# A change to a kernel

A Trainium2 kernel in Tile for eight cores. Each change is traced through the code before it is run; then its result is given, and at the end why.

## The inputs

From the reference program:

~~~python
D_MODEL = 1024
BATCH = 1
SEQ = 512
DEPTH = 1
SSM_EXPAND = 2
SSM_D_INNER = SSM_EXPAND * D_MODEL
SSM_HEAD_DIM = 64
SSM_N_HEADS = SSM_D_INNER // SSM_HEAD_DIM
SSM_N_GROUPS = 8
SSM_D_STATE = 128
SSM_CHUNK = 128
SSM_CONV_DIM = SSM_D_INNER + 2 * SSM_N_GROUPS * SSM_D_STATE
GDN_HEAD_K = 128
GDN_HEAD_V = 128
GDN_N_QK_HEADS = D_MODEL // GDN_HEAD_K
GDN_N_V_HEADS = 2 * GDN_N_QK_HEADS
GDN_KEY_DIM = GDN_N_QK_HEADS * GDN_HEAD_K
GDN_VAL_DIM = GDN_N_V_HEADS * GDN_HEAD_V
GDN_CHUNK = 64
GDN_CONV_DIM = 2 * GDN_KEY_DIM + GDN_VAL_DIM
CONV_K = 4
MLP_HIDDEN = 4 * D_MODEL
EPS = 1e-6
IN_SPLIT_SIZES = (SSM_D_INNER, SSM_CONV_DIM, SSM_N_HEADS, GDN_CONV_DIM, GDN_VAL_DIM,
                  GDN_N_V_HEADS, GDN_N_V_HEADS, D_MODEL, D_MODEL)
IN_PROJ_DIM = sum(IN_SPLIT_SIZES)
kernel_name = "hybrid_ssd_gdn_sandwich_adaln_block"
_first_inputs = setup_float32
_narrow_inputs = setup_float32
~~~

The reference program's inputs, by name, type and shape, before any split over the cores:

~~~text
x: bfloat16 [1, 512, 1024]
c: bfloat16 [1, 1024]
w_ada: bfloat16 [1, 1024, 6144]
b_ada: bfloat16 [1, 6144]
norm_mix_pre: bfloat16 [1, 1024]
norm_mix_post: bfloat16 [1, 1024]
w_in: bfloat16 [1, 1024, 14400]
ssm_conv_w: bfloat16 [1, 4, 4096]
ssm_conv_b: bfloat16 [1, 4096]
ssm_dt_bias: bfloat16 [1, 32]
ssm_A_log: bfloat16 [1, 32]
ssm_D: bfloat16 [1, 32]
ssm_norm_w: bfloat16 [1, 2048]
gdn_conv_w: bfloat16 [1, 4, 4096]
gdn_dt_bias: bfloat16 [1, 16]
gdn_A_log: bfloat16 [1, 16]
gdn_norm_w: bfloat16 [1, 128]
w_ssm_up: bfloat16 [1, 2048, 1024]
w_gdn_up: bfloat16 [1, 2048, 1024]
w_out: bfloat16 [1, 1024, 1024]
norm_mlp_pre: bfloat16 [1, 1024]
norm_mlp_post: bfloat16 [1, 1024]
w_mlp_up: bfloat16 [1, 1024, 4096]
w_mlp_down: bfloat16 [1, 4096, 1024]
~~~

## The kernel

This version passes the check below.

~~~python
import numpy as np
import ml_dtypes
import concourse.bass as bass
from concourse import mybir
BF = mybir.dt.bfloat16
F32 = mybir.dt.float32
U8 = mybir.dt.uint8
ACT = mybir.ActivationFunctionType
ALU = mybir.AluOpType
GROUPS = [list(range(8))]
EPS = 1e-6
S8 = ("core_a", "core_b", "hbm")
O_Z, O_X, O_B, O_C, O_DT = 0, 2048, 4096, 5120, 6144
O_Q, O_K, O_V, O_ZG, O_BG, O_AG, O_GS, O_GG = 6176, 7200, 8224, 10272, 12320, 12336, 12352, 13376
def input_shard_spec():
    return {
        "ssm_dt_bias": (None, S8), "ssm_A_log": (None, S8), "ssm_D": (None, S8),
        "gdn_dt_bias": (None, S8), "gdn_A_log": (None, S8), "ssm_norm_w": (None, S8),
        "w_mlp_up": (None, None, S8), "w_mlp_down": (None, S8, None),
    }
def _consts():
    i = np.arange(128)
    k, s = i[:, None], i[None, :]
    ident = (k == s)
    upper = (k <= s)
    lower = (k > s)
    ones = np.ones((128, 128))
    nstrict = -(k > s).astype(np.float32)
    em = np.zeros((128, 4, 2, 128))
    for r in range(8):
        for a in range(16):
            for t in range(4):
                for h in range(2):
                    em[r * 16 + a, t, h, h * 64 + t * 16 + a] = 1
    cb = np.concatenate([m.astype(np.float32) for m in (ident, upper, lower, ones, nstrict)] + [em.reshape(128, 1024)], 1)
    msk = np.zeros((128, 14, 128), np.uint8)
    for l in range(7):
        b = 1 << l
        m = ((k // b) % 2 == 1) & (s // b == k // b - 1)
        msk[:, 2 * l] = m
        msk[:, 2 * l + 1] = m.T
    pair = ((k % 64) == (s % 64)).astype(np.float32)
    half = np.zeros((128, 2, 128), np.float32)
    half[:, 0, :64] = 1
    half[:, 1, 64:] = 1
    cf = np.concatenate([ident.astype(np.float32), pair, half.reshape(128, 256)], 1).astype(np.float32)
    return cb.astype(ml_dtypes.bfloat16), msk.reshape(128, 14 * 128), cf
def kernel(tc, ins, outs):
    nc = tc.nc
    V, A, P, T = nc.vector, nc.scalar, nc.gpsimd, nc.tensor
    PW = nc.gpsimd
    out = outs[0]
    cb_np, msk_np, cf_np = _consts()
    cb_d = nc.inline_tensor(cb_np, name="cst_bf")
    mk_d = nc.inline_tensor(msk_np, name="cst_u8")
    cf_d = nc.inline_tensor(cf_np, name="cst_f32")
    pid = nc.sync.partition_id()
    pidg = nc.gpsimd.partition_id()
    with tc.sbuf_pool(name="ar", bufs=1) as AR, tc.sbuf_pool(name="w", bufs=1) as W, tc.sbuf_pool(name="sm", bufs=2) as SM, \
            tc.psum_pool(name="pa", bufs=3) as PA, tc.psum_pool(name="pb", bufs=3) as PB, tc.psum_pool(name="pc", bufs=2) as PC:
        S0 = 68 * 1024 + 256
        def at(off_kb, shape, dt, name):
            return AR.tile(shape, dt, name=name, offset=int(off_kb * 1024))
        def sat(off_kb, shape, dt, name):
            return AR.tile(shape, dt, name=name, offset=S0 + int(off_kb * 1024))
        def psa(dt=F32, n=512):
            return PA.tile([128, n], dt, name="psa", tag="psa")
        def psc(dt=F32, n=512):
            return PC.tile([128, n], dt, name="psc", tag="psc")
        def psb(dt=F32, n=512):
            return PB.tile([128, n], dt, name="psb", tag="psb")
        ctiny = W.tile([128, 8], F32, name="ctiny")
        V.memset(ctiny[:, 0:1], EPS)
        V.memset(ctiny[:, 1:2], 1.0)
        V.memset(ctiny[:, 2:6], -0.5)
        V.memset(ctiny[:, 6:7], EPS * EPS * 128)
        c_eps, c_one, c_mh, c_ee = ctiny[:, 0:1], ctiny[:, 1:2], ctiny[:, 2:6], ctiny[:, 6:7]
        xt = [at(12 + 2 * t, [128, 1024], BF, f"xt{t}") for t in range(4)]
        cT = W.tile([128, 8], BF, name="cT")
        wada = at(0, [128, 8, 3, 256], BF, "wada")
        bT = W.tile([128, 3, 2], BF, name="bT")
        mpre = W.tile([128, 8], BF, name="mpre")
        pida = nc.scalar.partition_id()
        def ada_load(j):
            nc.sync.dma_start(out=wada[:, :, j, :],
                              in_=ins["w_ada"][0][:, bass.ds(pid * 256 + j * 2048, 256)].rearrange("(k p) c -> p k c", p=128))
        def bada_load(j):
            nc.scalar.dma_start(out=bT[:, j, :], in_=ins["b_ada"][0, bass.ds(pida * 256 + j * 2048, 256)].rearrange("(h p) -> p h", p=128))
        nc.sync.dma_start(out=cT[:], in_=ins["c"][0].rearrange("(k p) -> p k", p=128))
        bada_load(0)
        cb = W.tile([128, cb_np.shape[1]], BF, name="cb")
        nc.scalar.dma_start(out=cb[:, 0:640], in_=cb_d[:, 0:640])
        nc.scalar.dma_start(out=mpre[:], in_=ins["norm_mix_pre"][0].rearrange("(k p) -> p k", p=128))
        A.preload_act_table_set("natural_log_exp_and_others")
        ada_load(0)
        for t in range(4):
            nc.sync.dma_start(out=xt[t][:], in_=ins["x"][0, t * 128:(t + 1) * 128, :])
        cf = W.tile([128, cf_np.shape[1]], F32, name="cf")
        ident, upper, lower, ones, nstrict = [cb[:, i * 128:(i + 1) * 128] for i in range(5)]
        em = cb[:, 640:1664].rearrange("p (i h m) -> p i h m", i=4, h=2)
        identf, pair = cf[:, 0:128], cf[:, 128:256]
        half = cf[:, 256:512].rearrange("p (h m) -> p h m", h=2)
        crow = W.tile([128, 128], BF, name="crow")
        rows = W.tile([128, 128], BF, name="rows")
        V.memset(crow[:], 0.0)
        P.memset(rows[:], 0.0)
        R_SCW, R_GCW, R_SCB = 0, 16, 32
        R_MPOST, R_LPRE, R_LPOST, R_SNW, R_GNW = 0, 8, 16, 24, 26
        scw, gcw = ins["ssm_conv_w"][0], ins["gdn_conv_w"][0]
        def two(src, n):
            return src.rearrange("t (b c) -> t b c", b=2)[:, :, bass.ds(pidg * n, n)]
        for r, n, src in (
                (R_GCW, 8, two(gcw[:, 0:2048], 128)),
                (R_GCW + 8, 8, gcw[:, bass.ds(pidg * 256 + 2048, 256)].rearrange("t (b c) -> t b c", b=2)),
                (R_SCW, 8, scw[:, bass.ds(pidg * 256, 256)].rearrange("t (b c) -> t b c", b=2)),
                (R_SCW + 8, 8, two(scw[:, 2048:4096], 128)),
                (R_SCB, 2, ins["ssm_conv_b"][0:1, bass.ds(pidg * 256, 256)].rearrange("o (a c) -> (o a) c", c=128)),
                (R_SCB + 2, 2, two(ins["ssm_conv_b"][0:1, 2048:4096], 128))):
            nc.gpsimd.dma_start(out=crow[r:r + n, :], in_=src)
        def conv_row(ti):
            return (R_SCW if ti < 4 else R_GCW) + ((ti % 4) // 2) * 8 + ti % 2
        vec = W.tile([128, 16], BF, name="vec")
        for off, n, nm in ((0, 2, "gdn_dt_bias"), (2, 4, "ssm_dt_bias"), (6, 2, "gdn_A_log"), (8, 4, "ssm_A_log")):
            nc.sync.dma_start(out=vec[:, off:off + n], in_=ins[nm][0:1, :].broadcast_to([128, n]))
        win = ins["w_in"][0]
        def wload(name, n, off, o):
            t = at(o, [128, 8, n], BF, name)
            nc.sync.dma_start(out=t[:], in_=win[:, bass.ds(pid * n + off, n)].rearrange("(k p) c -> p k c", p=128))
            return t
        wsm = at(20, [128, 8, 8], BF, "wsm")
        for o, n, off in ((0, 2, O_AG), (2, 4, O_DT), (6, 2, O_BG)):
            nc.sync.dma_start(out=wsm[:, :, o:o + n], in_=win[:, bass.ds(pid * n + off, n)].rearrange("(k p) c -> p k c", p=128))
        wk = wload("wk", 128, O_K, 20.25)
        wq = wload("wq", 128, O_Q, 22.25)
        wv = wload("wv", 256, O_V, 24.25)
        mk = W.tile([128, 14, 128], U8, name="mk")
        nc.sync.dma_start(out=mk[:], in_=mk_d[:, :].rearrange("p (a b) -> p a b", a=14))
        wB = wload("wB", 128, O_B, 28.25)
        wC = wload("wC", 128, O_C, 30.25)
        wx = wload("wx", 256, O_X, 32.25)
        nc.sync.dma_start(out=vec[:, 12:16], in_=ins["ssm_D"][0:1, :].broadcast_to([128, 4]))
        wz = wload("wz", 256, O_Z, 48)
        wzg = wload("wzg", 256, O_ZG, 52)
        ada_load(1)
        ada_load(2)
        wgs = wload("wgs", 128, O_GS, 56)
        wgg = wload("wgg", 128, O_GG, 58)
        nc.sync.dma_start(out=cb[:, 640:1664], in_=cb_d[:, 640:1664])
        nc.sync.dma_start(out=cf[:], in_=cf_d[:, :])
        xo = sat(22, [64, 1024], BF, "xo")
        nc.sync.dma_start(out=xo[:], in_=ins["x"][0, bass.ds(pid * 64, 64), :])
        for r, n, src in (
                (R_GNW, 1, ins["gdn_norm_w"][0:1, :]),
                (R_SNW, 2, ins["ssm_norm_w"][0].rearrange("(a c) -> a c", c=128)),
                (R_MPOST, 8, ins["norm_mix_post"][0].rearrange("(a c) -> a c", c=128)),
                (R_LPRE, 8, ins["norm_mlp_pre"][0].rearrange("(a c) -> a c", c=128)),
                (R_LPOST, 8, ins["norm_mlp_post"][0].rearrange("(a c) -> a c", c=128))):
            nc.sync.dma_start(out=rows[r:r + n, :], in_=src)
        wguB = W.tile([128, 8, 1024], BF, name="wguB")
        wguA = at(0, [128, 8, 1024], BF, "wguA")
        def wgu_load(t, q):
            for hf in range(2):
                nc.sync.dma_start(out=t[:, hf * 4:hf * 4 + 4, :], in_=ins["w_gdn_up"][0, q * 1024 + hf * 512:q * 1024 + hf * 512 + 512, :].rearrange("(k p) c -> p k c", p=128))
        wgu_load(wguB, 1)
        wguk = [wguA[:, k, :] for k in range(8)] + [wguB[:, k, :] for k in range(8)]
        def exchange(dst, src, stream=None, **kw):
            with tc.collective(replica_groups=GROUPS, shared_outs=[dst], sems=1, stream=stream) as cc:
                (recv,) = cc.sems
                inc = cc.remote_dma_broadcast_einops(dst, src, remote_sem=recv, **kw)
                cc.wait_inc(recv, inc, acquire=[dst])
        with tc.manual_schedule(engines={mybir.EngineType.PE, mybir.EngineType.Activation, mybir.EngineType.DVE, mybir.EngineType.Pool}):
            cs = SM.tile([128, 8], F32, name="cs")
            A.activation(cs[:], cT[:], ACT.Exp, scale=-1.0)
            V.tensor_scalar_add(cs[:], cs[:], 1.0)
            V.reciprocal(cs[:], cs[:])
            cact = SM.tile([128, 8], BF, name="cact")
            V.tensor_mul(cact[:], cs[:], cT[:])
            def mod_part(j0, n, name):
                ps = psb(F32, 8)
                for j in range(j0, j0 + n):
                    for hf in range(2):
                        c_ = (j - j0) * 2 + hf
                        for k in range(8):
                            T.matmul(ps[:, c_:c_ + 1], wada[:, k, j, hf * 128:hf * 128 + 128], cact[:, k:k + 1], start=k == 0, stop=k == 7)
                loc = W.tile([128, 2 * n], F32, name=name + "l")
                V.tensor_add(loc[:], ps[:, 0:2 * n], bT[:, j0:j0 + n, :].rearrange("p j h -> p (j h)"))
                full = W.tile([128, 8, 2 * n], F32, name=name)
                exchange(full[:], loc[:], repeat="R p f -> S p R f")
                return full
            hT = at(60, [128, 8, 512], BF, "hT")
            tps = [(psa if k < 2 else psc)(BF, 1024) for k in range(4)]
            xss = [SM.tile([128, 1], F32, name=f"ss{t}") for t in range(4)]
            xrs = [SM.tile([128, 1], F32, name=f"rs{t}") for t in range(4)]
            def x_sq(t):
                junk = sat(6 + 2 * t, [128, 1024], BF, f"junk{t}")
                if t % 2 == 0:
                    A.activation(junk[:], xt[t][:], ACT.Square, scale=1.0 / 32, accum_out=xss[t][:])
                else:
                    V.scalar_tensor_tensor(junk[:], xt[t][:], 1.0 / 1024, xt[t][:], ALU.mult, ALU.mult, accum_out=xss[t][:])
                P.tensor_scalar(xss[t][:], xss[t][:], EPS, 0.0, ALU.add, ALU.add)
                P.tensor_tensor(xrs[t][:], xss[t][:], c_mh[:, 0:1], ALU.pow)
            def x_tr(t):
                xn = sat(2 + 2 * (t % 2), [128, 1024], BF, f"xn{t}")
                V.tensor_scalar_mul(xn[:], xt[t][:], xrs[t][:])
                for k in range(8):
                    T.transpose(tps[k // 2][:, (k % 2) * 512 + t * 128:(k % 2) * 512 + t * 128 + 128], xn[:, k * 128:(k + 1) * 128], ident)
            modA = mod_part(0, 1, "modA")
            hps = psb()
            def heat(n):
                for _ in range(n):
                    T.matmul(hps[:], ident, cb[:, 0:512], start=True, stop=True)
            heat(8)
            x_sq(0)
            x_sq(1)
            x_sq(2)
            x_tr(0)
            x_sq(3)
            x_tr(1)
            x_tr(2)
            x_tr(3)
            heat(3)
            def bc(ap, n):
                return ap.unsqueeze(1).broadcast_to([128, n, ap.shape[-1]])
            eA = SM.tile([128, 6], F32, name="eA")
            A.activation(eA[:], vec[:, 6:12], ACT.Exp)
            sh1 = W.tile([128, 8], F32, name="sh1")
            S1 = W.tile([128, 8], F32, name="S1")
            V.scalar_tensor_tensor(S1[:], modA[:, 4:8, :].rearrange("p r h -> p (r h)"), 1.0, mpre[:], ALU.add, ALU.mult)
            V.tensor_copy(sh1[:], modA[:, 0:4, :].rearrange("p r h -> p (r h)"))
            def evict(k, act):
                src = tps[k // 2][:, (k % 2) * 512:(k % 2) * 512 + 512]
                if act:
                    A.activation(hT[:, k, :], src, ACT.Identity, bias=sh1[:, k:k + 1], scale=S1[:, k:k + 1])
                else:
                    V.tensor_scalar(hT[:, k, :], src, S1[:, k:k + 1], sh1[:, k:k + 1], ALU.mult, ALU.add)
            for k in (0, 1, 4):
                evict(k, True)
            for k in (2, 3, 6, 7, 5):
                evict(k, False)
            cr_ps = psb(BF, 128)
            T.transpose(cr_ps[:], crow[:], ident)
            cprm = W.tile([128, 128], BF, name="cprm")
            V.tensor_copy(cprm[:], cr_ps[:])
            cpb = W.tile([128, 4], F32, name="cpb")
            V.tensor_copy(cpb[:], cr_ps[:, R_SCB:R_SCB + 4])
            dg = at(36.25, [128, 8, 4, 128], BF, "dg")
            def mk_dg(ti, eng):
                r = conv_row(ti)
                cw = cprm[:, r:r + 8].rearrange("p (j b) -> p j b", b=2)[:, :, 0:1].broadcast_to([128, 4, 128])
                eng.tensor_tensor(dg[:, ti], bc(ident, 4), cw, ALU.mult)
            mk_dg(5, V)
            mk_dg(4, V)
            TT = sat(14, [128, 4, 2, 128], BF, "TT")
            RR = sat(16, [128, 4, 2, 128], BF, "RR")
            for g in range(2):
                V.tensor_copy(TT[:, 2 * g:2 * g + 2].rearrange("p c h l -> p (c h) l"), bc(ident, 4))
                V.tensor_copy(RR[:, 2 * g:2 * g + 2].rearrange("p c h l -> p (c h) l"), bc(ident, 4))
            def proj(wt, off):
                ps = psa()
                for i, k in enumerate((0, 2, 3, 1, 6, 7, 4, 5)):
                    T.matmul(ps[:], wt[:, k, off:off + 128], hT[:, k, :], start=i == 0, stop=i == 7)
                return ps
            coff = {"kT": 18, "qT": 19, "vT0": 20, "vT1": 21, "kn": 22, "qn": 23, "BT": 28, "CT": 29, "xT0": 30, "xT1": 31}
            def conv_in(ps, ti):
                ci = SM.tile([128, 516], BF, name="ci", bufs=3)
                V.memset(ci[:, 0:4], 0.0)
                if ti >= 4:
                    V.tensor_copy(ci[:, 4:516], ps[:])
                else:
                    A.copy(ci[:, 4:516], ps[:])
                return ci
            def conv_mm(ci, ti, name):
                p2 = psa()
                for j in range(4):
                    T.matmul(p2[:], dg[:, ti, j, :], ci[:, j + 1:j + 513], start=j == 0, stop=j == 3)
                return p2
            def conv_out(p2, ti, name):
                o = sat(coff[name], [128, 512], BF, name)
                if ti < 4:
                    A.activation(o[:], p2[:], ACT.Silu, bias=cpb[:, ti:ti + 1])
                else:
                    A.activation(o[:], p2[:], ACT.Silu)
                return o
            def conv(wt, off, ti, name):
                return conv_out(conv_mm(conv_in(proj(wt, off), ti), ti, name), ti, name)
            pk = proj(wk, 0)
            sps = psb()
            for c in range(4):
                for k in range(8):
                    T.matmul(sps[:, c * 8:c * 8 + 8], hT[:, k, c * 128:(c + 1) * 128], wsm[:, k, :], start=k == 0, stop=k == 7)
            pq = proj(wq, 0)
            sv = sps[:, 0:32].rearrange("p (c e) -> p c e", e=8)
            raw = SM.tile([128, 4, 6], F32, name="raw")
            V.tensor_tensor(raw[:], sv[:, :, 0:6], bc(vec[:, 0:6], 4), ALU.add)
            ax = SM.tile([128, 4, 6], F32, name="ax")
            V.scalar_tensor_tensor(ax[:], raw[:], -1.0, raw[:], ALU.mult, ALU.max)
            A.activation(ax[:], ax[:], ACT.Exp, scale=-1.0)
            A.activation(ax[:], ax[:], ACT.Ln, bias=c_one)
            sp = W.tile([128, 4, 6], F32, name="sp")
            V.scalar_tensor_tensor(sp[:], raw[:], 0.0, ax[:], ALU.max, ALU.add)
            av = W.tile([128, 4, 6], F32, name="av")
            V.scalar_tensor_tensor(av[:], sp[:], -1.0, bc(eA[:], 4), ALU.mult, ALU.mult)
            beta = W.tile([128, 4, 2], F32, name="beta")
            A.activation(beta[:], sv[:, :, 6:8], ACT.Exp, scale=-1.0)
            V.tensor_scalar_add(beta[:], beta[:], 1.0)
            V.reciprocal(beta[:], beta[:])
            avb = W.tile([128, 24], BF, name="avb")
            V.tensor_copy(avb[:, 0:8].rearrange("p (c h) -> p c h", h=2), av[:, :, 0:2])
            V.tensor_copy(avb[:, 8:24].rearrange("p (c h) -> p c h", h=4), av[:, :, 2:6])
            wps = psb()
            T.matmul(wps[:, 0:24], lower, avb[:], start=True, stop=True)
            T.matmul(wps[:, 24:48], upper, avb[:], start=True, stop=True)
            wsE = W.tile([128, 48], F32, name="wsE")
            A.activation(wsE[:], wps[:, 0:48], ACT.Exp)
            wsG, wsS = wsE[:, 0:8].rearrange("p (c h) -> p c h", h=2), wsE[:, 8:24].rearrange("p (c h) -> p c h", h=4)
            ecG = wsE[:, 24:32].rearrange("p (c h) -> p c h", h=2)
            ck = conv_in(pk, 5)
            DTg = sat(40, [128, 4, 2, 128], BF, "DTg")
            EBg = sat(42, [128, 4, 2, 128], BF, "EBg")
            DTs = sat(44, [128, 4, 4, 128], BF, "DTs")
            EBs = sat(48, [128, 4, 4, 128], BF, "EBs")
            DN = sat(0, [128, 4, 2, 128], BF, "DN")
            def masked(eng, t, mask, lo):
                eng.tensor_tensor(t[:], bc(mask, 8), avb[:, lo:lo + 8].unsqueeze(2).broadcast_to([128, 8, 128]), ALU.mult)
                return t
            def decay(dst, st, src, q, pool=psb):
                d = pool()
                T.matmul(d[:], st, src[:, q * 4:q * 4 + 4, :].rearrange("p a l -> p (a l)"), start=True, stop=True)
                A.activation(dst, d[:], ACT.Exp)
            fl = lambda t, c, n: t[:, c:c + n].rearrange("p c h l -> p (c h l)")
            aU = masked(V, sat(32, [128, 8, 128], BF, "aU"), upper, 0)
            aL = masked(P, sat(34, [128, 8, 128], BF, "aL"), lower, 0)
            mk_dg(6, P)
            mk_dg(7, P)
            p2k = conv_mm(ck, 5, "kT")
            cq = conv_in(pq, 4)
            p2q = conv_mm(cq, 4, "qT")
            pv0 = proj(wv, 0)
            kT = conv_out(p2k, 5, "kT")
            qT = conv_out(p2q, 4, "qT")
            def tok_sumsq(src, name):
                sq = SM.tile([128, 512], BF, name="sq")
                V.tensor_mul(sq[:], src[:], src[:])
                ps = psb(F32, 4)
                for c in range(4):
                    T.matmul(ps[:, c:c + 1], sq[:, c * 128:(c + 1) * 128], ones[:, 0:1], start=True, stop=True)
                o = W.tile([128, 4], F32, name=name)
                V.tensor_scalar_add(o[:], ps[:], EPS)
                return o
            ksq = tok_sumsq(kT, "ksq")
            rk2 = W.tile([128, 4], F32, name="rk2")
            V.reciprocal(rk2[:], ksq[:])
            rk1 = W.tile([128, 4], F32, name="rk1")
            P.tensor_tensor(rk1[:], ksq[:], c_mh, ALU.pow)
            def e2(ap):
                return ap.unsqueeze(2).broadcast_to([128, 4, 2])
            bk2 = W.tile([128, 4, 2], F32, name="bk2")
            V.tensor_tensor(bk2[:], beta[:], e2(rk2[:]), ALU.mult)
            NA = sat(2, [128, 4, 2, 128], BF, "NA")
            AT = sat(4, [128, 4, 2, 128], BF, "AT")
            QE = sat(6, [128, 4, 2, 128], BF, "QE")
            VB = sat(8, [128, 4, 2, 128], BF, "VB")
            KBE = sat(10, [128, 4, 2, 128], BF, "KBE")
            KD = sat(12, [128, 4, 2, 128], BF, "KD")
            def b2(ap, n=2):
                return ap.unsqueeze(1).broadcast_to([128, n, 128])
            def dmm(st, src, q, pool):
                d = pool()
                T.matmul(d[:], st, src[:, q * 4:q * 4 + 4, :].rearrange("p a l -> p (a l)"), start=True, stop=True)
                return d
            dN = [dmm(upper, aL, q, psb) for q in range(2)]
            for q in range(2):
                A.activation(fl(DN, 2 * q, 2), dN[q][:], ACT.Exp)
            kk = psc()
            for c in range(4):
                T.matmul(kk[:, c * 128:(c + 1) * 128], kT[:, c * 128:(c + 1) * 128], kT[:, c * 128:(c + 1) * 128], start=True, stop=True)
            kkm = SM.tile([128, 4, 128], BF, name="kkm", bufs=1)
            V.tensor_tensor(kkm[:], kk[:].rearrange("p (c l) -> p c l", c=4), bc(nstrict, 4), ALU.mult)
            for c in range(4):
                for h in range(2):
                    V.scalar_tensor_tensor(NA[:, c, h, :], DN[:, c, h, :], bk2[:, c, h:h + 1], kkm[:, c, :], ALU.mult, ALU.mult)
            qk = psc()
            for c in range(4):
                T.matmul(qk[:, c * 128:(c + 1) * 128], kT[:, c * 128:(c + 1) * 128], qT[:, c * 128:(c + 1) * 128], start=True, stop=True)
            for q in range(2):
                decay(fl(DTg, 2 * q, 2), lower, aU, q)
            for q in range(2):
                decay(fl(EBg, 2 * q, 2), ones, aU, q)
            qkm = sat(36, [128, 4, 128], BF, "qkm")
            V.tensor_tensor(qkm[:], qk[:].rearrange("p (c l) -> p c l", c=4), bc(upper, 4), ALU.mult)
            be2 = W.tile([128, 4, 2], F32, name="be2")
            P.tensor_tensor(be2[:], bk2[:], ecG, ALU.mult)
            bv = W.tile([128, 4, 2], F32, name="bv")
            P.tensor_tensor(bv[:], beta[:], e2(rk1[:]), ALU.mult)
            Dc = W.tile([128, 2], F32, name="Dc")
            for i in range(2):
                for hh in range(2):
                    P.tensor_copy(Dc[hh * 64:hh * 64 + 64, i:i + 1], vec[hh * 64:hh * 64 + 64, 12 + 2 * i + hh:13 + 2 * i + hh])
        aUs = [masked(P, sat(28 + 2 * i, [128, 8, 128], BF, f"aUs{i}"), upper, 8 + 8 * i) for i in range(2)]
        for ti in (2, 3, 0, 1):
            mk_dg(ti, P)
        for j in (1, 2):
            bada_load(j)
        modB = mod_part(1, 2, "modB")
        wgu_load(wguA, 0)
        wup = W.tile([128, 8, 512], BF, name="wup")
        nc.sync.dma_start(out=wup[:], in_=ins["w_mlp_up"][0].rearrange("(k p) c -> p k c", p=128))
        prob = lambda t, g: t[:, 2 * g:2 * g + 2].rearrange("p c h l -> p (c h) l")
        for l in range(7):
            for g in range(2):
                n_, t_, r_ = prob(NA, g), prob(TT, g), prob(RR, g)
                p1 = psb()
                p1v = p1[:].rearrange("p (a l) -> p a l", a=4)
                if l == 0:
                    V.copy_predicated(t_, b2(mk[:, 0, :], 4), n_)
                    for q in range(4):
                        T.matmul(p1v[:, q, :], n_[:, q, :], ident, start=True, stop=True)
                    V.copy_predicated(r_, b2(mk[:, 1, :], 4), p1v)
                    continue
                for q in range(4):
                    T.matmul(p1v[:, q, :], n_[:, q, :], r_[:, q, :], start=True, stop=True)
                pp = SM.tile([128, 4, 128], BF, name="pp")
                A.activation(pp[:], p1v, ACT.Copy)
                p2 = psb()
                p2v = p2[:].rearrange("p (a l) -> p a l", a=4)
                for q in range(4):
                    T.matmul(p2v[:, q, :], t_[:, q, :], pp[:, q, :], start=True, stop=True)
                if l < 6:
                    p3 = psb()
                    p3v = p3[:].rearrange("p (a l) -> p a l", a=4)
                    for q in range(4):
                        T.matmul(p3v[:, q, :], pp[:, q, :], t_[:, q, :], start=True, stop=True)
                V.copy_predicated(r_, b2(mk[:, 2 * l + 1, :], 4), p2v)
                if l < 6:
                    V.copy_predicated(t_, b2(mk[:, 2 * l, :], 4), p3v)
        qsq = tok_sumsq(qT, "qsq")
        V.tensor_scalar_mul(qsq[:], qsq[:], EPS * 128)
        with tc.manual_schedule(engines={mybir.EngineType.Activation}):
            for c in range(4):
                decay(fl(DTs, c, 1), lower, aUs[c // 2], c % 2, psc)
                decay(fl(EBs, c, 1), ones, aUs[c // 2], c % 2, psc)
            pv1 = proj(wv, 128)
            vT = [conv_out(conv_mm(conv_in(pv0, 6), 6, "vT0"), 6, "vT0")]
            vT.append(conv_out(conv_mm(conv_in(pv1, 7), 7, "vT1"), 7, "vT1"))
        for c in range(4):
            sl = slice(c * 128, (c + 1) * 128)
            V.tensor_tensor(AT[:, c], DTg[:, c], b2(qkm[:, c, :]), ALU.mult)
            tp = psc(BF, 384)
            T.transpose(tp[:, 0:128], kT[:, sl], ident)
            T.transpose(tp[:, 128:256], vT[0][:, sl], ident)
            T.transpose(tp[:, 256:384], vT[1][:, sl], ident)
            for h in range(2):
                if c > 0:
                    A.activation(KBE[:, c, h, :], tp[:, 0:128], ACT.Copy, scale=be2[:, c, h:h + 1])
                if c < 3:
                    A.activation(KD[:, c, h, :], tp[:, 0:128], ACT.Copy, scale=wsG[:, c, h:h + 1])
                A.activation(VB[:, c, h, :], tp[:, 128 + h * 128:256 + h * 128], ACT.Copy, scale=bv[:, c, h:h + 1])
        for c in range(1, 4):
            P.tensor_tensor(QE[:, c], EBg[:, c], b2(qT[:, c * 128:(c + 1) * 128]), ALU.mult)
        ST = [[W.tile([128, 128], BF, name=f"ST{h}_{i}") for i in range(2)] for h in range(2)]
        oT = [sat(24 + h, [128, 512], BF, f"oT{h}") for h in range(2)]
        for c in range(4):
            for h in range(2):
                if c > 0:
                    wp = psb(F32, 128)
                    T.matmul(wp[:], KBE[:, c, h, :], RR[:, c, h, :], start=True, stop=True)
                    wT = SM.tile([128, 128], BF, name="wT")
                    A.mul(wT[:], wp[:], -1.0)
                vp = psb(F32, 128)
                T.matmul(vp[:], RR[:, c, h, :], VB[:, c, h, :], start=True, stop=c == 0)
                if c > 0:
                    T.matmul(vp[:], wT[:], ST[h][c % 2][:], start=False, stop=True)
                vn = SM.tile([128, 128], BF, name="vn")
                V.tensor_copy(vn[:], vp[:])
                op = psb(F32, 128)
                if c > 0:
                    T.matmul(op[:], ST[h][c % 2][:], QE[:, c, h, :], start=True, stop=False)
                T.matmul(op[:], vn[:], AT[:, c, h, :], start=c == 0, stop=True)
                A.copy(oT[h][:, c * 128:(c + 1) * 128], op[:])
                if c < 3:
                    sp_ = psb(F32, 128)
                    T.matmul(sp_[:], KD[:, c, h, :], vn[:], start=True, stop=True)
                    nxt = ST[h][(c + 1) % 2]
                    if c == 0:
                        V.tensor_copy(nxt[:], sp_[:])
                    else:
                        V.scalar_tensor_tensor(nxt[:], ST[h][c % 2][:], EBg[:, c, h, 127:128], sp_[:], ALU.mult, ALU.add)
        pr_ps = psb(BF, 128)
        T.transpose(pr_ps[:], rows[:], ident)
        prm = W.tile([128, 128], F32, name="prm")
        V.tensor_copy(prm[:], pr_ps[:])
        BT = conv(wB, 0, 2, "BT")
        CT = conv(wC, 0, 3, "CT")
        xT = [conv(wx, 128 * i, i, f"xT{i}") for i in range(2)]
        Sst = [W.tile([128, 4, 64], BF, name=f"Sst{i}") for i in range(2)]
        ecl = W.tile([128, 4, 4, 1], BF, name="ecl")
        P.tensor_copy(ecl[:], EBs[:, :, :, 127:128])
        xds, xws, Bss = [], [], []
        for c in range(4):
            sl = slice(c * 128, (c + 1) * 128)
            cps = psc(F32, 128)
            T.matmul(cps[:], BT[:, sl], CT[:, sl], start=True, stop=True)
            cbm = SM.tile([128, 128], BF, name="cbm")
            V.tensor_mul(cbm[:], cps[:], upper)
            V.tensor_tensor(DTs[:, c], DTs[:, c], b2(cbm[:], 4), ALU.mult)
            if c > 0:
                P.tensor_tensor(EBs[:, c], EBs[:, c], b2(CT[:, sl], 4), ALU.mult)
        for c in range(4):
            sl = slice(c * 128, (c + 1) * 128)
            tp = psc(BF, 384)
            T.transpose(tp[:, 0:128], xT[0][:, sl], ident)
            T.transpose(tp[:, 128:256], xT[1][:, sl], ident)
            T.transpose(tp[:, 256:384], BT[:, sl], ident)
            xd = SM.tile([128, 4, 64], BF, name="xd", bufs=4)
            V.tensor_tensor(xd[:], tp[:, 0:256].rearrange("p (h q) -> p h q", h=4),
                            sp[:, c, 2:6].unsqueeze(2).broadcast_to([128, 4, 64]), ALU.mult)
            xds.append(xd)
            if c < 3:
                xw = SM.tile([128, 4, 64], BF, name="xw", bufs=3)
                V.tensor_tensor(xw[:], xd[:], wsS[:, c, :].unsqueeze(2).broadcast_to([128, 4, 64]), ALU.mult)
                xws.append(xw)
                Bs = SM.tile([128, 128], BF, name="Bs", bufs=3)
                A.copy(Bs[:], tp[:, 256:384])
                Bss.append(Bs)
        def ssd_chunk(c):
            sl = slice(c * 128, (c + 1) * 128)
            if c < 3:
                sps_ = psb(F32, 256)
                T.matmul(sps_[:], Bss[c][:], xws[c][:].rearrange("p h q -> p (h q)"), start=True, stop=True)
                nxt = Sst[(c + 1) % 2]
                pv = sps_[:].rearrange("p (h q) -> p h q", h=4)
                if c == 0:
                    A.copy(nxt[:], pv)
                else:
                    V.tensor_tensor(nxt[:], Sst[c % 2][:], ecl[:, c].broadcast_to([128, 4, 64]), ALU.mult)
                    V.tensor_tensor(nxt[:], nxt[:], pv, ALU.add)
            yp2 = psc(F32, 256)
            for i in range(2):
                yp = yp2[:, i * 128:i * 128 + 128]
                T.matmul(yp, dD[:, i, :], xT[i][:, sl], start=True, stop=False)
                for hh in range(2):
                    h = 2 * i + hh
                    o = yp[hh * 64:hh * 64 + 64, :]
                    T.matmul(o, xds[c][:, h, :], DTs[:, c, h, :], start=False, stop=c == 0)
                    if c > 0:
                        T.matmul(o, Sst[c % 2][:, h, :], EBs[:, c, h, :], start=False, stop=True)
            V.tensor_tensor(yz[:, :, sl], yp2[:].rearrange("p (i l) -> p i l", i=2), zs[:, :, sl], ALU.mult)
        def silu_proj(wt, dst):
            for i in range(2):
                ps = proj(wt, 128 * i)
                A.activation(dst[:, i, :], ps[:], ACT.Silu)
        ygs = W.tile([128, 8, 2, 64], BF, name="ygs")
        ygd = W.tile([128, 8, 2, 64], BF, name="ygd")
        gts = W.tile([128, 8, 2, 64], BF, name="gts")
        gdst = W.tile([128, 8, 2, 64], BF, name="gdst")
        fl3 = lambda t: t[:].rearrange("p r a t -> p r (a t)")
        v8 = lambda ap: ap.rearrange("p (s t) -> p s t", s=8)
        zs = sat(32, [128, 2, 512], BF, "zs")
        silu_proj(wz, zs)
        yz = sat(36, [128, 2, 512], BF, "yz")
        dD = SM.tile([128, 2, 128], BF, name="xw", bufs=3)
        for i in range(2):
            P.tensor_scalar(dD[:, i, :], ident, Dc[:, i:i + 1], 0.0, ALU.mult, ALU.add)
        for c in range(4):
            ssd_chunk(c)
        def rstd_bcast(ps, scale, extra):
            t = SM.tile([128, 4], F32, name="nt")
            if extra is None:
                V.tensor_scalar(t[:], ps[:], scale, EPS, ALU.mult, ALU.add)
            else:
                V.scalar_tensor_tensor(t[:], ps[:], scale, extra, ALU.mult, ALU.add)
            P.tensor_tensor(t[:], t[:], c_mh, ALU.pow)
            rb = psb()
            for c in range(4):
                dd = SM.tile([128, 128], BF, name="dd")
                if extra is None or c >= 2:
                    V.tensor_scalar_mul(dd[:], ident, t[:, c:c + 1])
                else:
                    A.mul(dd[:], ident, t[:, c:c + 1])
                T.matmul(rb[:, c * 128:(c + 1) * 128], ones, dd[:], start=True, stop=True)
            return rb
        sqs = sat(38, [128, 2, 512], BF, "sqs")
        V.tensor_mul(sqs[:], yz[:], yz[:])
        ps = psb(F32, 4)
        for c in range(4):
            for i in range(2):
                T.matmul(ps[:, c:c + 1], sqs[:, i, c * 128:(c + 1) * 128], ones[:, 0:1], start=i == 0, stop=i == 1)
        rb = rstd_bcast(ps, 1.0 / 256, None)
        yss = W.tile([128, 8, 2, 64], BF, name="yss")
        ysd = W.tile([128, 8, 2, 64], BF, name="ysd")
        for i in range(2):
            V.scalar_tensor_tensor(yss[:, :, i, :], v8(yz[:, i, :]), prm[:, R_SNW + i:R_SNW + i + 1], v8(rb[:]), ALU.mult, ALU.mult)
        exchange(fl3(ysd), fl3(yss), stream="s", rearrange="R p S f -> S p R f")
        zg = sat(26, [128, 2, 512], BF, "zg")
        silu_proj(wzg, zg)
        zws, gsq = [], []
        for h in range(2):
            zw = SM.tile([128, 512], BF, name="zw")
            V.tensor_scalar_mul(zw[:], zg[:, h, :], prm[:, R_GNW:R_GNW + 1])
            V.tensor_mul(zw[:], zw[:], oT[h][:])
            zws.append(zw)
            sq = SM.tile([128, 512], BF, name="sq")
            V.tensor_mul(sq[:], oT[h][:], oT[h][:])
            gsq.append(sq)
        for h in range(2):
            ps = psb(F32, 4)
            for c in range(4):
                T.matmul(ps[:, c:c + 1], gsq[h][:, c * 128:(c + 1) * 128], ones[:, 0:1], start=True, stop=True)
            rb = rstd_bcast(ps, 1.0 / 128, qsq[:])
            V.tensor_tensor(ygs[:, :, h, :], v8(zws[h][:]), v8(rb[:]), ALU.mult)
        exchange(fl3(ygd), fl3(ygs), stream="g", rearrange="R p S f -> S p R f")
        with tc.manual_schedule(engines={mybir.EngineType.Activation}):
            for i, w_ in enumerate((wgs, wgg)):
                ps = proj(w_, 0)
                th = sat(44 + i, [128, 512], BF, f"th{i}")
                A.activation(th[:], ps[:], ACT.Tanh, scale=0.5)
                V.tensor_scalar(gts[:, :, i, :], th[:].rearrange("p (s t) -> p s t", s=8), 0.5, 0.5, ALU.mult, ALU.add)
            A.preload_act_table_set("natural_log_exp_and_others")
        exchange(fl3(gdst), fl3(gts), stream="t", rearrange="R p S f -> S p R f")
        wsuq = [at(16 + 8 * q, [128, 4, 1024], BF, f"wsu{q}") for q in range(4)]
        wo = sat(0, [128, 8, 1024], BF, "wo")
        for hf in range(2):
            nc.sync.dma_start(out=wo[:, hf * 4:hf * 4 + 4, :], in_=ins["w_out"][0, hf * 512:hf * 512 + 512, :].rearrange("(k p) c -> p k c", p=128))
        def wsu_load(q):
            nc.sync.dma_start(out=wsuq[q][:], in_=ins["w_ssm_up"][0, q * 512:(q + 1) * 512, :].rearrange("(k p) c -> p k c", p=128))
        wsuk = [wsuq[k // 4][:, k % 4, :] for k in range(16)]
        wsu_load(0)
        wsu_load(1)
        wsu_load(2)
        wsu_load(3)
        v42 = lambda ap: ap.rearrange("p (r h) -> p r h", h=2)
        G1 = W.tile([128, 8], F32, name="G1")
        V.tensor_tensor(v42(G1[:]), modB[:, 0:4, 0:2], v42(prm[:, R_MPOST:R_MPOST + 8]), ALU.mult)
        sh2 = W.tile([128, 8], F32, name="sh2")
        V.tensor_copy(v42(sh2[:]), modB[:, 4:8, 0:2])
        S2 = W.tile([128, 8], F32, name="S2")
        V.scalar_tensor_tensor(v42(S2[:]), modB[:, 0:4, 2:4], 1.0, v42(prm[:, R_LPRE:R_LPRE + 8]), ALU.add, ALU.mult)
        xoT = W.tile([128, 8, 64], F32, name="xoT")
        xp = psa(BF, 512)
        for k in range(8):
            T.transpose(xp[:, k * 64:(k + 1) * 64], xo[:, k * 128:(k + 1) * 128], ident[0:64, 0:64])
        A.copy(xoT[:].rearrange("p k t -> p (k t)"), xp[:])
        def up_half(wt, src, q):
            ps = psa(F32, 256)
            for d in range(4):
                for k in range(16):
                    T.matmul(ps[:, d * 64:(d + 1) * 64], wt[k][:, (4 * q + d) * 128:(4 * q + d + 1) * 128], src[:, k // 2, k % 2, :], start=k == 0, stop=k == 15)
            return ps[:].rearrange("p (d t) -> p d t", d=4)
        mg = at(64, [128, 8, 64], F32, "mg")
        ms = at(66, [128, 8, 64], F32, "ms")
        mT = W.tile([128, 8, 64], BF, name="mT")
        qs = [slice(4 * q, 4 * q + 4) for q in range(2)]
        for q in range(2):
            V.tensor_tensor(ms[:, qs[q]], up_half(wsuk, ysd, q), gdst[:, qs[q], 0, :], ALU.mult)
        for q in range(2):
            V.tensor_tensor(mg[:, qs[q]], up_half(wguk, ygd, q), gdst[:, qs[q], 1, :], ALU.mult)
            V.tensor_add(mT[:, qs[q]], mg[:, qs[q]], ms[:, qs[q]])
        opv = []
        for q in range(2):
            ps = psa(F32, 256)
            for d in range(4):
                for k in range(8):
                    T.matmul(ps[:, d * 64:(d + 1) * 64], wo[:, k, (4 * q + d) * 128:(4 * q + d + 1) * 128], mT[:, k, :], start=k == 0, stop=k == 7)
            opv.append(ps[:].rearrange("p (d t) -> p d t", d=4))
        wdn = at(16, [128, 4, 1024], BF, "wdn")
        nc.sync.dma_start(out=wdn[:], in_=ins["w_mlp_down"][0].rearrange("(k p) c -> p k c", p=128))
        b64 = lambda ap: ap.unsqueeze(2).broadcast_to([128, 4, 64])
        bt4 = lambda ap: ap.unsqueeze(1).broadcast_to([128, 4, 64])
        def rms64(sqv, dt, name):
            ps = psb(F32, 64)
            for k in range(8):
                T.matmul(ps[:], ones, sqv[:, k, :], start=k == 0, stop=k == 7)
            A.activation(ps[:], ps[:], ACT.Ln, bias=c_eps, scale=1.0 / 1024)
            r = SM.tile([128, 64], dt, name=name)
            A.activation(r[:], ps[:], ACT.Exp, scale=-0.5)
            return r
        sq1 = SM.tile([128, 8, 64], BF, name="sq1")
        og = SM.tile([128, 8, 64], F32, name="og", bufs=1)
        for q in range(2):
            A.activation(sq1[:, qs[q]], opv[q], ACT.Square)
            V.tensor_tensor(og[:, qs[q]], opv[q], b64(G1[:, qs[q]]), ALU.mult)
        r1 = rms64(sq1, F32, "r1")
        x1 = W.tile([128, 8, 64], F32, name="x1")
        sq2 = SM.tile([128, 8, 64], BF, name="sq1")
        for q in range(2):
            V.tensor_tensor(og[:, qs[q]], og[:, qs[q]], bt4(r1[:]), ALU.mult)
            V.tensor_add(x1[:, qs[q]], og[:, qs[q]], xoT[:, qs[q]])
            A.activation(sq2[:, qs[q]], x1[:, qs[q]], ACT.Square)
        xs2 = SM.tile([128, 8, 64], F32, name="og", bufs=1)
        for q in range(2):
            V.tensor_tensor(xs2[:, qs[q]], x1[:, qs[q]], b64(S2[:, qs[q]]), ALU.mult)
        r2 = rms64(sq2, F32, "r1")
        h2 = W.tile([128, 8, 64], BF, name="h2")
        h2a = [sat(16 + 4 * q, [128, 8, 4, 64], BF, f"h2a{q}") for q in range(2)]
        for q in range(2):
            ks = slice(4 * q, 4 * q + 4)
            V.tensor_tensor(xs2[:, ks], xs2[:, ks], r2[:].unsqueeze(1).broadcast_to([128, 4, 64]), ALU.mult)
            V.tensor_tensor(h2[:, ks], xs2[:, ks], sh2[:, ks].unsqueeze(2).broadcast_to([128, 4, 64]), ALU.add)
            exchange(h2a[q][:].rearrange("p r k t -> p r (k t)"), h2[:, ks].rearrange("p k t -> p (k t)"), stream="gs"[q], repeat="R p f -> S p R f")
        G2 = W.tile([128, 8], F32, name="G2")
        V.tensor_tensor(v42(G2[:]), modB[:, 4:8, 2:4], v42(prm[:, R_LPOST:R_LPOST + 8]), ALU.mult)
        dgk = sat(40, [128, 8, 128], F32, "dgk")
        P.tensor_tensor(dgk[:], bc(identf, 8), G2[:].unsqueeze(2).broadcast_to([128, 8, 128]), ALU.mult)
        g2p = psa()
        for k in range(4):
            for hh in range(2):
                T.matmul(g2p[:, k * 128:(k + 1) * 128], half[:, hh, :], dgk[:, hh * 4 + k, :], start=hh == 0, stop=hh == 1)
        g2r = W.tile([128, 512], F32, name="g2r")
        A.copy(g2r[:], g2p[:])
        hps = psb()
        for _ in range(4):
            T.matmul(hps[:], h2[:, 0:2, :].rearrange("p k t -> p (k t)"), wdn[:, 0, 0:512], start=True, stop=True)
        hid = [sat(48 + m, [128, 512], BF, f"hid{m}") for m in range(4)]
        ups = [psa(), psa(), psa(), psb()]
        for q in range(2):
            for m in range(4):
                for k in range(4):
                    T.matmul(ups[m][:], wup[:, 4 * q + k, m * 128:(m + 1) * 128], h2a[q][:, :, k, :], start=q + k == 0, stop=q + k == 4)
        for m in range(4):
            ps = ups[m]
            rl = SM.tile([128, 512], BF, name="sq")
            A.activation(rl[:].rearrange("p (i s a) -> p s i a", i=4, s=8), ps[:].rearrange("p (s i a) -> p s i a", s=8, i=4), ACT.Relu)
            V.tensor_mul(hid[m][:], rl[:], rl[:])
        x1p = psb()
        for k in range(4):
            for hh in range(2):
                T.matmul(x1p[hh * 64:hh * 64 + 64, k * 128:(k + 1) * 128], x1[:, hh * 4 + k, :], identf, start=True, stop=True)
        x1r = W.tile([128, 512], F32, name="x1r")
        A.copy(x1r[:], x1p[:])
        dsrc = sat(24, [128, 4, 1024], BF, "dsrc")
        ddst = [sat(32 + 4 * q, [128, 2, 1024], BF, f"ddst{q}") for q in range(2)]
        fp = psb()
        for i in range(4):
            for n in range(2):
                ps = psa()
                for m in range(4):
                    lt = hid[m][:, i * 128:(i + 1) * 128]
                    T.matmul(ps[:], lt, wdn[:, m, n * 512:(n + 1) * 512], start=m == 0, stop=m == 3)
                if n == 0:
                    A.copy(dsrc[:, i, 0:512], ps[:])
                else:
                    V.tensor_copy(dsrc[:, i, 512:1024], ps[:])
            if i % 2:
                exchange(ddst[i // 2][:].rearrange("p i d -> p (i d)"), dsrc[:, i - 1:i + 1, :].rearrange("p i d -> p (i d)"), stream="gs"[i // 2], rearrange="R (S a) f -> S (R a) f")
        hp2 = psb()
        for _ in range(9):
            T.matmul(hp2[:], dsrc[:, 3, 896:1024], wdn[:, 0, 0:512], start=True, stop=True)
        for i in range(4):
            for hh in range(2):
                T.matmul(fp[:], em[:, i, hh, :], ddst[i // 2][:, i % 2, hh * 512:(hh + 1) * 512], start=i + hh == 0, stop=i + hh == 4)
        junk2 = SM.tile([128, 512], BF, name="sq")
        fs = SM.tile([128, 1], F32, name="fs")
        A.activation(junk2[:], fp[:], ACT.Square, accum_out=fs[:])
        fg = SM.tile([128, 8, 64], F32, name="og", bufs=1)[:].rearrange("p a b -> p (a b)")
        V.tensor_tensor(fg, fp[:], g2r[:], ALU.mult)
        f2 = psb(F32, 1)
        T.matmul(f2[:], pair, fs[:], start=True, stop=True)
        fr = SM.tile([128, 1], F32, name="fr")
        A.activation(fr[:], f2[:], ACT.Ln, bias=c_eps, scale=1.0 / 1024)
        A.activation(fr[:], fr[:], ACT.Exp, scale=-0.5)
        fo = W.tile([128, 512], BF, name="fo")
        fa = [sat(40 + 4 * q, [128, 8, 256], BF, f"fa{q}") for q in range(2)]
        ov = out[0].rearrange("(r t) (h f) -> h t r f", r=8, h=2)
        for q in range(2):
            cs_ = slice(256 * q, 256 * q + 256)
            V.scalar_tensor_tensor(fo[:, cs_], fg[:, cs_], fr[:], x1r[:, cs_], ALU.mult, ALU.add)
            exchange(fa[q][:], fo[:, cs_], stream="gs"[q], repeat="R p f -> S p R f")
        for q in range(2):
            cs_ = slice(256 * q, 256 * q + 256)
            nc.sync.dma_start(out=ov[0][:, :, cs_], in_=fa[q][0:64])
            nc.scalar.dma_start(out=ov[1][:, :, cs_], in_=fa[q][64:128])
~~~

## The check

Each version is built for the chip and then run in the instruction-level simulator with its race detector on. The run must end, and the outputs must be finite and agree with the reference within bounds. A version can fail by a data race, a semaphore race, a deadlock, NaN or inf, wrong values, a read of memory that it has not written, or a refusal by the build. The simulator fills memory that was never written with NaN and refuses most reads of bytes that still belong to an earlier tile. Tile gives a tile its slot at its first write; tiles of one tag take their slots in the order in which the code first writes them, while other ready work may be reordered; a deadlock over slots is found when the kernel is built. The race detector takes semaphore waits and drains, with what follows from them, as order. Queue order serves between TensorE's matmuls and transposes, except in the row-tile case below; on another engine it does not order a compute instruction's write after an earlier compute instruction's read, whatever the distance. It also counts as data races, when nothing orders them, two engines on one PSUM bank and 32-partition quadrant, reads included; two matmuls from different row tiles of one tiling mode into one bank and quadrant; and two Pool instructions in which different Q7 cores both read or both write the same 16 partitions, the cores being counted from each operand's start partition. A wait on an engine's compute instruction covers its earlier compute instructions. Most reads of SBUF or PSUM bytes last written under another tensor's name are refused, padding included.

## Change 1, to the kernel above

~~~diff
--- before.py
+++ after.py
@@ -241,6 +241,8 @@
             T.transpose(cr_ps[:], crow[:], ident)
             cprm = W.tile([128, 128], BF, name="cprm")
             V.tensor_copy(cprm[:], cr_ps[:])
+            cpf = W.tile([128, 32], F32, name="cpf")
+            V.tensor_copy(cpf[:], cr_ps[:, 0:32])
             cpb = W.tile([128, 4], F32, name="cpb")
             V.tensor_copy(cpb[:], cr_ps[:, R_SCB:R_SCB + 4])
             dg = at(36.25, [128, 8, 4, 128], BF, "dg")
@@ -397,7 +399,7 @@
                 for hh in range(2):
                     P.tensor_copy(Dc[hh * 64:hh * 64 + 64, i:i + 1], vec[hh * 64:hh * 64 + 64, 12 + 2 * i + hh:13 + 2 * i + hh])
         aUs = [masked(P, sat(28 + 2 * i, [128, 8, 128], BF, f"aUs{i}"), upper, 8 + 8 * i) for i in range(2)]
-        for ti in (2, 3, 0, 1):
+        for ti in (2, 3):
             mk_dg(ti, P)
         for j in (1, 2):
             bada_load(j)
@@ -489,9 +491,19 @@
         T.transpose(pr_ps[:], rows[:], ident)
         prm = W.tile([128, 128], F32, name="prm")
         V.tensor_copy(prm[:], pr_ps[:])
+        def conv_pool(wt, off, ti, name):
+            ci = conv_in(proj(wt, off), ti)
+            acc = sat(24 + 2 * ti, [128, 512], F32, f"pacc{ti}")
+            r = conv_row(ti)
+            P.tensor_scalar(acc[:], ci[:, 1:513], cpf[:, r:r + 1], 0.0, ALU.mult, ALU.add)
+            for j in range(1, 4):
+                tmp = SM.tile([128, 512], BF, name="zw")
+                P.tensor_scalar(tmp[:], ci[:, j + 1:j + 513], cpf[:, r + 2 * j:r + 2 * j + 1], 0.0, ALU.mult, ALU.add)
+                P.tensor_tensor(acc[:], acc[:], tmp[:], ALU.add)
+            return conv_out(acc, ti, name)
         BT = conv(wB, 0, 2, "BT")
         CT = conv(wC, 0, 3, "CT")
-        xT = [conv(wx, 128 * i, i, f"xT{i}") for i in range(2)]
+        xT = [conv_pool(wx, 128 * i, i, f"xT{i}") for i in range(2)]
         Sst = [W.tile([128, 4, 64], BF, name=f"Sst{i}") for i in range(2)]
         ecl = W.tile([128, 4, 4, 1], BF, name="ecl")
         P.tensor_copy(ecl[:], EBs[:, :, :, 127:128])
~~~

### Trace

1. Hunks in order.
 - `cpf`: new `W` tile [128,32] F32, copied on VectorE from `cr_ps[:, 0:32]`, a PSUM transpose output of tag `psb`.
 - The `mk_dg` loop drops ti 0 and 1, so `dg[:, 0]` and `dg[:, 1]` lose their writer.
 - `conv_pool`: `conv_in` as before, `pacc{ti}` at `sat(24 + 2 * ti)` F32 [128,512], `tmp` in `SM` under the name "zw", all arithmetic on GpSimd, then `conv_out`.
 - `xT` now comes from `conv_pool` for ti 0 and 1.

2. `cpf`. It is written by `V.tensor_copy(cpf[:], cr_ps[:, 0:32])` after the transpose into `cr_ps`, beside two VectorE copies from the same bank. All three reads are on one engine, so no second engine enters the bank through this line. The source is columns 0 to 31 of a 128-column tile that the transpose fills whole. `crow` was zeroed first, so every column is defined. The output is fp32 in SBUF. This closes.

3. The dropped diagonals. Who still reads `dg[:, 0]` or `dg[:, 1]`? `conv_mm` reads `dg[:, ti, j, :]`; its remaining calls use ti 5, 4, 6, 7, 2 and 3 (`conv(wB, 0, 2, ...)`, `conv(wC, 0, 3, ...)`). The x path no longer calls `conv_mm`. Nothing reads the unwritten parts.

4. Taps. `conv_row(0)` is 0 and `conv_row(1)` is 1. `mk_dg` takes `cprm[:, r:r+8]` viewed as (j b) with b=2 and index 0, which is column r+2j. `conv_pool` takes column r for j=0 and r+2, r+4, r+6 after it; for ti=1 the last is column 7, inside 32. The windows `ci[:, 1:513]` to `ci[:, 4:516]` equal `ci[:, j+1:j+513]` of `conv_mm`. The arithmetic matches, with bf16 rounding of three products.

5. Engine legality. GpSimd cannot access PSUM, by the Trainium skill's PSUM page. Operands `ci`, `cpf`, `acc` and `tmp` are all in SBUF, so that rule is kept. `conv_out` reads `acc` on ScalarE from SBUF, with `cpb[:, ti:ti+1]` as bias. Legal.

6. Bytes of `pacc`. A [128,512] F32 tile takes 2048 bytes per partition. `pacc0` covers 24 to 26 KiB past S0; `pacc1` covers 26 to 28 KiB. Who else lives there?
 - `oT = [sat(24 + h, [128, 512], BF, ...)]`: 1024 bytes each, so `oT0` is 24 to 25 KiB and `oT1` is 25 to 26 KiB. `pacc0` covers both exactly.
 - `zg = sat(26, [128, 2, 512], BF, "zg")`: 2048 bytes, 26 to 28 KiB, exactly `pacc1`.
 - `xo` ends at 24 KiB, and `BT` starts at 28. Neither is touched.

7. Is `oT` still live when `pacc0` is written? `oT` is filled by `A.copy(oT[h][:, c * 128:(c + 1) * 128], op[:])` in the delta loop, before `conv_pool` in the code. Its readers come much later: `V.tensor_mul(zw[:], zw[:], oT[h][:])` and `V.tensor_mul(sq[:], oT[h][:], oT[h][:])`, after `silu_proj(wzg, zg)` and the SSD chunks. The lifetimes overlap in code order: `oT` written, `pacc0` written, `oT` read. A tile's release depends on all its accessors, so `pacc0`, which needs its bytes at its first write `P.tensor_scalar(acc[:], ci[:, 1:513], ...)`, must wait for both `oT` tiles to be read for the last time.

8. Could the scheduler satisfy this by moving the `oT` readers ahead of `pacc0`? The manual schedule over PE, Activation, DVE and Pool has ended by then, so ready work may move. The `oT` reader with `zw` needs the gdn `zw` tile, first written by `V.tensor_scalar_mul(zw[:], zg[:, h, :], ...)`. That tile shares tag "zw" in `SM`, which has `bufs=2`, and the `tmp` tiles use the same name. Tag order by code is: tmp j=1, 2, 3 for ti=0, tmp j=1, 2, 3 for ti=1, then gdn zw for h=0 and h=1. First writes keep that order.

9. The slots by hand.
 - tmp ti=0 j=1 takes slot 0. Its writer needs only `ci` and `cpf`, so it can run early.
 - tmp j=2 takes slot 1.
 - tmp j=3 needs slot 0 back, which waits for the reader `P.tensor_tensor(acc[:], acc[:], tmp[:], ALU.add)` of j=1.
 - That add needs `acc`, whose first write waits for `oT0` and `oT1` to be released.
 - The release of `oT0` waits for the multiply with gdn zw h=0, the seventh tile of the tag.
 - The seventh tile cannot be written before the third has been.
 The third tmp therefore waits on itself through `pacc0`, `oT` and "zw". No reordering breaks the cycle, since the tag order is fixed.

10. The second overlap adds another route. `zg` is declared after `pacc1` on the same bytes. If `pacc1` is written first, `zg` waits for the `conv_out` of `xT1`. That lies behind the tmp tiles of ti=1, again behind `pacc0`, while the `oT` readers with `zw` need `zg`. If `zg` were written first instead, the "zw" cycle of step 9 remains unchanged.

11. Would the other outcome, overwriting without a wait, be possible? Then the read of `oT` would meet bytes last written under `pacc0` and be refused as another tile's data. That requires the placed tile at an explicit offset to take its bytes without waiting for a release. The passing code reuses such bytes often (`zs` at 32 over `aU`, `wo` at 0 over `DN`, `NA` and others), and with ordinary work reorderable those reuses need waits on the earlier tile's accessors. The waiting reading is the better supported one.

12. Remaining places. `ci` with `bufs=3` has its GpSimd readers end with the taps and holds no extra tile. The Pool chain on `acc` works partition by partition from start partition 0, so each Q7 core reads only its own 16 partitions. Nothing further arises there.

13. Weighing: `pacc0` sits on `oT` while `oT` still has readers, and the shared tag "zw" prevents moving those readers forward. The wait cycle holds on every schedule and should be found while the kernel is built, before any simulated value exists. A refused read of `oT` is the weaker alternative. The forecast is a deadlock over slots.

Verdict before the run: it deadlocks (chance of passing: 3 in 100).

### Result

The version deadlocked.

~~~text
concourse.bass_interp.DeadlockException: Deadlock detected!
Tile wdn_1787 (needed by I-1788, InstDMACopy from kernel.py::678) is waiting for a slot of tag 'offset=16384 bytes=8192 bufs=1 align_bytes=32' of pool 'ar' (bufs=1); all of that tag's slots are held by wsu0_1424.
Tile zw_1098 (needed by I-1099, InstTensorScalarPtr from kernel.py::501) is waiting for a slot of tag 'zw' (without tag= or offset=, a tile's tag is its name) of pool 'sm' (bufs=2); all of that tag's slots are held by zw_1092, zw_1095.
Tile pacc0_1090 (needed by I-1091, InstTensorScalarPtr from kernel.py::498) is waiting for a slot of tag 'offset=94464 bytes=2048 bufs=1 align_bytes=32' of pool 'ar' (bufs=1); live tiles on the bytes of that tag's free slots: oT0_924, oT1_925.
Tile zg_1311 (needed by I-1321, InstActivation from kernel.py::563) is waiting for a slot of tag 'offset=96512 bytes=2048 bufs=1 align_bytes=32' of pool 'ar' (bufs=1); all of that tag's slots are held by pacc1_1115.
Tile psa_1405 (needed by I-1406, InstMatmult from kernel.py::263) is waiting for a slot of tag 'psa' (without tag= or offset=, a tile's tag is its name) of pool 'pa' (bufs=3); all of that tag's slots are held by psa_1312, psa_1322, psa_1393.
Tile th0_1402 (needed by I-1403, InstActivation from kernel.py::628) is waiting for a slot of tag 'offset=114944 bytes=1024 bufs=1 align_bytes=32' of pool 'ar' (bufs=1); live tiles on the bytes of that tag's free slots: DTs_423.
If the tiles on a line above must be live at the same time, raise bufs= for their tag or give some of them another tag.
If tiles on the same bytes must be live at the same time, give one of them other bytes, for example with offset= or a larger ring window.
Core 0, ins I-1094, InstTensorTensor from kernel.py::502 deadlocked waiting for instruction I-1091, InstTensorScalarPtr from kernel.py::498 to complete in instruction I-1094
[cut]
~~~

## Trying a fix

Steps 6 to 10 found it: `pacc0_1090` at offset 94464 waits for live `oT0_924` and `oT1_925`, while `zw_1098` finds both slots held; `zg_1311` waits at 96512 for `pacc1_1115`. The accumulators need idle bytes: 34 KiB, behind `aL`, and 38 KiB, before `sqs`.

~~~diff
--- before.py
+++ after.py
@@ -494,5 +494,5 @@
         def conv_pool(wt, off, ti, name):
             ci = conv_in(proj(wt, off), ti)
-            acc = sat(24 + 2 * ti, [128, 512], F32, f"pacc{ti}")
+            acc = sat(34 + 4 * ti, [128, 512], F32, f"pacc{ti}")
             r = conv_row(ti)
             P.tensor_scalar(acc[:], ci[:, 1:513], cpf[:, r:r + 1], 0.0, ALU.mult, ALU.add)
~~~

`pacc0` then follows only `aL`, whose last readers are the two `dN` matmuls. `pacc1` precedes `sqs`, which needs `xT1` through `yz` anyway. Each add can run and free its "zw" slot, so the six `tmp` tiles drain before the gated tiles. No space is added. Remaining risks are the Pool add of fp32 with bf16, the bf16 rounding of three products, and `ddst0` and `ddst1` now also waiting for these bytes; all look small. Chance of passing: 87 in 100.

The patched version passed the check.

The run confirms that the deadlock is gone, that the check accepts Pool's fp32 plus bf16 adds, and that the outputs stay within bounds with three rounded products; the patched version was not run on a chip. It cures the fault for the check. `pacc1` now shares bytes with `sqs` instead of `zg`, but `sqs` depends on `xT1` already. Nothing of the change is given up.

## Why change 1 failed

Two rules of Tile decide the case. Overlapping placed tiles keep their first writes in program order, each waiting for the last use of the tiles written earlier on its bytes. By the check's text, tiles of one tag are first written in code order. Before the change, only the gated-norm code used "zw", and the next tile on the bytes of `oT` was `dsrc`, written after the last reads of `oT`.

On a chip. The build stops while the instructions are being ordered, so no program exists and nothing reaches a chip.

The trace in hindsight. The forecast was right. Steps 7 to 9 decided it: the late `oT` readers, then the two "zw" slots and the seventh tile of the tag. Step 11 rested on an inference about placed tiles waiting for earlier ones; the message settles it in favour of waiting. Step 10 left open which of `pacc1` and `zg` came first: program order puts `pacc1` first, and the message shows it holding the bytes. That second overlap, on 26 to 28 KiB, is absent from the patched version. The list in step 6 is incomplete: `dsrc`, at 24 to 32 KiB, also covers both accumulators, but it is written late and plays no part in the cycle.

To carry over. When a change places a scratch tile at a fixed offset, list the tiles on those bytes and find their last readers in code order; then check whether a reader that comes after the new tile's first write needs, directly or through other tiles, a slot, bytes or a value that must wait for the new tile.
